# A change to a kernel

A Trainium2 kernel in Tile. Each change is traced through the code before it is run; then its result is given, and at the end why.

## The inputs

From the reference program:

~~~python
D_MODEL = 1024
BATCH = 1
SEQ = 2048
DEPTH = 1
GRID_W = 64
CTX_LEN = 256
N_DA_HEADS = 4
DA_HEAD_DIM = 64
DA_V_DIM = 2 * DA_HEAD_DIM
QK_WIDTH = N_DA_HEADS * 2 * DA_HEAD_DIM
ATTN_WIDTH = N_DA_HEADS * DA_V_DIM
N_FOURIER_GROUPS = 4
FOURIER_GROUP_DIM = 128
FOURIER_WIDTH = N_FOURIER_GROUPS * FOURIER_GROUP_DIM
MIX_WIDTH = ATTN_WIDTH + FOURIER_WIDTH
IN_PROJ_WIDTH = 2 * QK_WIDTH + ATTN_WIDTH + FOURIER_WIDTH
ROPE_THETA = 10000.0
ROPE_AXIS_DIM = DA_HEAD_DIM // 2
Q_BLOCK = 128
N_GROUPS = 4
EXPERTS_PER_GROUP = 8
N_EXPERTS = N_GROUPS * EXPERTS_PER_GROUP
TOP_K = 2
D_EXPERT = 512
MOE_BLOCK = 128
N_MOD = 6
EPS = 1e-6
kernel_name = 'hybrid_diffattn_fnet_hmoe_dit_block'
_drawn_inputs = setup_inputs
def setup_inputs(seed: int = 0) -> dict:
    key = jax.random.key(seed)
    ks = jax.random.split(key, 24)
    f32 = jnp.float32
    nrm = lambda k, shape, std: jax.random.normal(k, shape, f32) * std
    L = DEPTH
    return {
        'x': nrm(ks[0], (BATCH, SEQ, D_MODEL), 1.0),
        'c': nrm(ks[1], (BATCH, D_MODEL), 1.0),
        'ctx': nrm(ks[2], (BATCH, CTX_LEN, D_MODEL), 1.0),
        'c_ctx': nrm(ks[3], (D_MODEL,), 1.0),
        'w_ada': nrm(ks[4], (L, D_MODEL, N_MOD * D_MODEL), 0.5 * D_MODEL ** -0.5),
        'b_ada': nrm(ks[5], (L, N_MOD * D_MODEL), 0.02),
        'g_mix_norm': 1.0 + nrm(ks[6], (L, D_MODEL), 0.02),
        'g_ffn_norm': 1.0 + nrm(ks[7], (L, D_MODEL), 0.02),
        'w_in': nrm(ks[8], (L, D_MODEL, IN_PROJ_WIDTH), D_MODEL ** -0.5),
        'lambda_q1': nrm(ks[9], (L, DA_HEAD_DIM), 0.1),
        'lambda_k1': nrm(ks[10], (L, DA_HEAD_DIM), 0.1),
        'lambda_q2': nrm(ks[11], (L, DA_HEAD_DIM), 0.1),
        'lambda_k2': nrm(ks[12], (L, DA_HEAD_DIM), 0.1),
        'g_subln': 1.0 + nrm(ks[13], (L, DA_V_DIM), 0.02),
        'w_fourier': nrm(ks[14], (L, N_FOURIER_GROUPS, FOURIER_GROUP_DIM, FOURIER_GROUP_DIM), FOURIER_GROUP_DIM ** -0.5),
        'w_out': nrm(ks[15], (L, MIX_WIDTH, D_MODEL), MIX_WIDTH ** -0.5),
        'w_router_group': nrm(ks[16], (L, D_MODEL, N_GROUPS), D_MODEL ** -0.5),
        'b_router_group': nrm(ks[17], (L, N_GROUPS), 0.01),
        'w_router_expert': nrm(ks[18], (L, D_MODEL, N_EXPERTS), D_MODEL ** -0.5),
        'b_router_expert': nrm(ks[19], (L, N_EXPERTS), 0.01),
        'w_gate': nrm(ks[20], (L, N_EXPERTS, D_MODEL, D_EXPERT), D_MODEL ** -0.5),
        'w_up': nrm(ks[21], (L, N_EXPERTS, D_MODEL, D_EXPERT), D_MODEL ** -0.5),
        'w_down': nrm(ks[22], (L, N_EXPERTS, D_EXPERT, D_MODEL), D_EXPERT ** -0.5),
        'g_final': 1.0 + nrm(ks[23], (D_MODEL,), 0.02),
    }
def setup_inputs(seed=0):
    import zlib
    import numpy as np
    out = dict(_drawn_inputs(seed))
    spreads = {}
    factors = {'ctx': 2.986,
     'g_mix_norm': 7.957,
     'g_ffn_norm': 4.597,
     'lambda_q1': 8.0,
     'lambda_k1': 8.0,
     'lambda_q2': 4.203,
     'lambda_k2': 7.792,
     'g_subln': 8.0,
     'b_router_group': 8.0,
     'b_router_expert': 8.0,
     'g_final': 2.912}
    for name, (base, spread) in spreads.items():
        noise = np.random.default_rng([zlib.crc32(name.encode()), seed]).standard_normal(out[name].shape)
        drawn = base * np.exp(spread * noise) if base else spread * noise
        out[name] = __import__('jax').numpy.asarray(drawn.astype(out[name].dtype))
    for name, factor in factors.items():
        out[name] = (out[name] * factor).astype(out[name].dtype)
    return out
~~~

## The kernel

This version passes the check below. Parts that the changes do not touch are left out, as marked.

~~~python
import math
from contextlib import ExitStack
import numpy as np
import concourse.bass as bass
import concourse.tile as tile
from concourse import mybir
from concourse.masks import make_identity
F32 = mybir.dt.float32
F32R = mybir.dt.float32r
I32 = mybir.dt.int32
AF = mybir.ActivationFunctionType
OP = mybir.AluOpType
AX = mybir.AxisListType
PSUM = bass.MemoryType.PSUM
N, D, NC = 2048, 1024, 256
NT, ND = N // 128, D // 128
# ... lines 17 to 20 left out
NE, NG, EG, DE = 32, 4, 8, 512
# ... lines 22 to 61 left out
def split(nc, hi, lo, src):
    nc.scalar.activation(hi, src, AF.Copy)
    nc.vector.tensor_sub(lo, src, hi.bitcast(F32))
# ... lines 65 to 70 left out
    nc.gpsimd.tensor_tensor(out, out, G.mhalf, op=OP.pow)
def bcast(ap, parts=128):
    return bass.AP(tensor=ap.tensor, offset=ap.offset, ap=[[0, parts]] + list(ap.ap))
def stage_ada(tc, A, G, pool, pa, P):
    nc = tc.nc
    with tc.tile_pool(name="boot", bufs=8, reuse_waits="tile") as boot, \
            tc.tile_pool(name="pb", bufs=4, space=PSUM, reuse_waits="tile") as pb:
        def load(src, j):
            out = []
            for u in range(2):
                out.append(boot.tile([128, 4, 512], F32, name="boot"))
                nc.sync.dma_start(out[u], src[u * 512:(u + 1) * 512, j * 512:(j + 1) * 512]
                                  .rearrange("(t p) n -> p t n", p=128))
            return out
# ... lines 85 to 88 left out
        key = load(A["w_in"][0], 1)
# ... lines 90 to 101 left out
        rows = {}
        def products(j):
            rows[j] = pb.tile([2, 512], F32, name="pmod")
# ... lines 105 to 115 left out
        def total(j):
            acc, rows[j] = rows[j], pb.tile([2, 512], F32, name="pmod")
# ... lines 118 to 134 left out
        G.mod = pool.tile([128, 2 * ND, 2], F32, name="mod")
        nc.vector.tensor_add(G.mod, p, gb[:, :2 * ND, None].to_broadcast([128, 2 * ND, 2]))
        G.gs = pool.tile([128, ND, 2], F32, name="gs")
        nc.vector.tensor_scalar(G.gs, G.mod[:, ND:, :], 1.0, math.sqrt(D), op0=OP.add, op1=OP.mult)
        nc.vector.tensor_mul(G.gs, G.gs, gb[:, 2 * ND:, None].to_broadcast([128, ND, 2]))
def stage_in(tc, A, S, G, wp, raw, P, first):
    nc = tc.nc
    with ExitStack() as ctx:
        wk = ctx.enter_context(tc.tile_pool(name="wk", bufs=2, reuse_waits="tile"))
        pt = ctx.enter_context(tc.tile_pool(name="pt", bufs=2, space=PSUM, reuse_waits="tile"))
        pm = ctx.enter_context(tc.tile_pool(name="pm", bufs=5, space=PSUM, reuse_waits="tile"))
        wh, wl = P.wh, P.wl
# ... lines 147 to 154 left out
        def start(src, t, queue=nc.sync):
            x = wk.tile([128, D], F32, name="x")
            queue.dma_start(x, src[t * 128:(t + 1) * 128, :])
            ss = wk.tile([128, 3], F32, name="ss")
            for u in range(2):
                sq = wk.tile([128, 4, 128], F32, name="hf", bufs=1)
                nc.scalar.activation(sq.rearrange("p t n -> p (t n)"), x[:, u * 512:(u + 1) * 512], AF.Square,
                                     accum_out=ss[:, u:u + 1])
# ... lines 163 to 189 left out
            rt = wk.tile([128, 2, DH], F32, name="rt")
# ... lines 191 to 216 left out
        def store(p, i):
            z = halves(128)
            split(nc, z[:, 0], z[:, 1], p)
            nc.sync.dma_start(S.v[:, i].rearrange("x p v -> p x v"), z.bitcast(F32))
# ... lines 221 to 243 left out
        order = [b * 4 + t for t in range(4) for b in range(4)]
        tiles = [(A["ctx"][0], t, 1) for t in range(2)] + [(A["x"][0], t, 0) for t in order]
# ... lines 246 to 343 left out
def stage_attn(tc, A, S, G, kv, head, q0, late):
# ... lines 345 to 359 left out
    with ExitStack() as outer, ExitStack() as ctx:
        sm = outer.enter_context(tc.tile_pool(name="sm", bufs=4, reuse_waits="tile"))
        ep = outer.enter_context(tc.tile_pool(name="ep", bufs=2, reuse_waits="tile"))
        ps = outer.enter_context(tc.tile_pool(name="aps", bufs=2, space=PSUM, reuse_waits="tile"))
        oe = outer.enter_context(tc.tile_pool(name="oe", bufs=1, reuse_waits="tile"))
        oc = outer.enter_context(tc.tile_pool(name="oc", bufs=1, reuse_waits="tile"))
        late.manual.enter_context(tc.manual_schedule())
        at = ctx.enter_context(tc.tile_pool(name="at", bufs=8, reuse_waits="tile"))
        wk = ctx.enter_context(tc.tile_pool(name="awk", bufs=2, reuse_waits="tile"))
        P = Out(tc, A, S, G, kv, ep, oe, ps)
        P.sm, P.late = sm, late
        KV, Q, E, ST, AT, O = {}, {}, {}, {}, {}, {}
# ... lines 372 to 374 left out
        def load_q(g):
            Q[g] = sm.tile([128, 2, 2, 256], F32R, name="q", bufs=3)
            load_queries(nc, S, Q[g], g)
        def score(i, c):
# ... lines 379 to 394 left out
            nc.vector.tensor_scalar(E[i][m][:, c * CH:(c + 1) * CH].rearrange("p (u k) -> p u k", u=2), p[:, :, :hw],
                                    -SC, None, op0=OP.mult, op1=OP.min,
                                    accum_out=st[:, 3 * m + c:3 * m + c + 1])
# ... lines 398 to 400 left out
        def expo(i, m, u):
# ... lines 402 to 404 left out
            nc.scalar.activation(e, e, AF.Exp, scale=-1.0, bias=st[:, 6 + m:7 + m],
                                 accum_out=st[:, 8 + 2 * u + m:9 + 2 * u + m])
# ... lines 407 to 418 left out
        def scale(i, c, engine):
            e = E[i][1][:, c * CH:(c + 1) * CH]
            w = ST[i][:, 17:18]
            if engine == "act":
                nc.scalar.activation(e, e, AF.Copy, scale=w)
            elif engine == "dve":
                nc.vector.tensor_scalar(e, e, w, None, op0=OP.mult)
            else:
                nc.gpsimd.tensor_mul(e, e, w.to_broadcast([128, CH]))
# ... lines 428 to 435 left out
            p = ps.tile([128, 3, 128], F32, name="tp", bufs=3)
# ... lines 437 to 462 left out
                t.p = ps.tile([128, 2], F32, name="tp", bufs=3)
# ... lines 464 to 469 left out
                t.p = ps.tile([128, 256], F32, name="tp", bufs=3)
# ... lines 471 to 485 left out
        def put(s, order, f, *a):
            at_slot.setdefault(s, []).append((order, f, a))
# ... lines 488 to 517 left out
        def early(t):
            if t == 0:
                P.load(t, *P.queries())
            elif t == 1:
                P.load(t, *(oe.tile([128, ND, 128], F32R, name=n) for n in ("oh", "ol")))
# ... lines 523 to 536 left out
        for step, slot in enumerate((3, 5, 11, 16, 21)):
# ... lines 538 to 546 left out
def attn_lambda(A, G, nc, t):
    v = t[:, :4 * DH].rearrange("p (i d) -> p i d", i=4)
    e, g, junk = t[:, 256:258], t[:, 258:259], t[:, 320:384]
# ... lines 550 to 553 left out
    for i in range(2):
        nc.vector.scalar_tensor_tensor(junk, v[:, 2 * i], 1.0, v[:, 2 * i + 1], op0=OP.mult, op1=OP.mult,
                                       accum_out=e[:, i:i + 1])
    nc.scalar.activation(e, e, AF.Exp)
    G.lam = G.pool.tile([128, 1], F32, name="lam")
    nc.vector.tensor_scalar(G.lam, e[:, 1:2], e[:, 0:1], -0.2, op0=OP.subtract, op1=OP.add)
    G.gsub = G.pool.tile([128, 1], F32, name="gsub")
# ... lines 561 to 584 left out
class Spectra:
    def __init__(self, tc, A, S, kv):
        self.nc, self.A, self.S, self.kv = tc.nc, A, S, kv
        self.wh, self.wl = {}, {}
# ... lines 589 to 594 left out
    def room(self, name):
        if name[1] not in "AB":
            return self.wp.tile([128, ND, 512], F32R, name=name)
        t = kv_tile(self.kv, name)
        self.spare[name] = t[:2, ND * 512:]
        return t[:, :ND * 512].rearrange("p (t n) -> p t n", t=ND)
# ... lines 601 to 610 left out
        A, nc = self.A, self.nc
# ... lines 612 to 627 left out
        self.rows, self.sign = self.spare["kA"], self.spare["vA"]
# ... lines 629 to 637 left out
def stage_fourier(tc, A, S, G, wp, raw, P):
    nc = tc.nc
    T, F, pair, cw = P.T, P.F, P.pair, P.cw
    with ExitStack() as ctx:
        tb = ctx.enter_context(tc.tile_pool(name="ftb", bufs=1, reuse_waits="tile"))
        wk = ctx.enter_context(tc.tile_pool(name="fwk", bufs=2, reuse_waits="tile"))
        ps = ctx.enter_context(tc.tile_pool(name="fps", bufs=6, space=PSUM, reuse_waits="tile"))
        pu = ctx.enter_context(tc.tile_pool(name="fpu", bufs=1, space=PSUM, reuse_waits="tile"))
        rows, odd = P.rows, P.sign
# ... lines 647 to 651 left out
        R, last = {}, {}
        def spectrum(x, g):
# ... lines 654 to 665 left out
            if x == 0:
                nc.tensor.matmul(p, rows[:, gs], odd, start=False, stop=True)
                pl = pu.tile([128, 2], F32, name="pl")
                for n in range(4):
                    for y, f in enumerate((fh, fl)):
                        nc.tensor.matmul(pl, f[:, n, gs], sign[:, n // 2, :], start=n + y == 0, stop=n == 3 and y == 1)
                last[g] = tb.tile([128, 1], F32, name="last", bufs=4)
                nc.vector.tensor_copy(last[g], pl[:, 0:1])
            split(nc, R[x][0][:, g, :], R[x][1][:, g, :], p)
        def mix(par, g):
            uv = []
            for x in range(2):
                p = ps.tile([128, 512], F32, name="pf")
                rh, rl = R[par + 2 * x]
                mm3(nc, p, cw[x].h[:, g, :], cw[x].l[:, g, :], rh[:, g, :], rl[:, g, :], True, True)
                uv.append(p)
# ... lines 682 to 689 left out
            if par == 0:
                pl = pu.tile([128, 2], F32, name="pl2")
                nc.tensor.matmul(pl[:, 0:1], cw[0].h[:, g, :].bitcast(F32), last[g], start=True, stop=False)
                nc.tensor.matmul(pl[:, 0:1], cw[0].l[:, g, :].bitcast(F32), last[g], start=False, stop=True)
# ... lines 694 to 713 left out
        for g in range(H):
            spectrum(3, g)
            if g:
                mix(1, g - 1)
        mix(1, H - 1)
    return head, q
# ... lines 720 to 725 stand in the diff
        self.tc, self.A, self.S, self.G, self.ps = tc, A, S, G, ps
        self.kv, self.ep, self.oe = kv, ep, oe
        self.L, self.raw, self.w = {}, {}, {}
    def weights(self, j, step):
        nc = self.tc.nc
        if step == 0:
# ... lines 732 to 738 left out
        u = step - 1
# ... lines 740 to 746 left out
        split(nc, h[:, u], l[:, u], self.raw[j][:, u])
    def shared(self, step):
        nc, S = self.tc.nc, self.S
        if step == 0:
# ... lines 751 to 753 left out
        elif step == 1:
            self.x = {u: self.raw[1][:, u] for u in range(2)}
        elif step == 2:
            self.sh2, self.x[2] = (self.raw[2][:, u] for u in range(2))
            nc.sync.dma_start(self.sh2, bcast(S.mod[0, D:2 * D]))
        elif step == 3:
            gf, self.x[3] = (self.raw[3][:, u] for u in range(2))
            nc.sync.dma_start(gf, bcast(self.A["g_ffn_norm"][0]))
            nc.vector.tensor_scalar(self.g2, self.g2, 1.0, math.sqrt(D), op0=OP.add, op1=OP.mult)
            nc.vector.tensor_mul(self.g2, self.g2, gf)
# ... lines 764 to 769 left out
    def load(self, t, h, l):
        nc = self.tc.nc
        L = self.L[t] = K()
        L.h, L.l, L.p = h, l, {}
        ts = slice(t * 128, (t + 1) * 128)
        nc.sync.dma_start(h.bitcast(F32), self.S.mh[:, :, ts].rearrange("c p n -> p c n"))
        nc.sync.dma_start(l.bitcast(F32), self.S.ml[:, :, ts].rearrange("c p n -> p c n"))
    def load_x(self, t):
        L = self.L[t]
        L.x = self.x[t % 4]
        self.tc.nc.sync.dma_start(L.x, self.A["x"][0, t * 128:(t + 1) * 128, :])
    def project(self, t, g):
        L = self.L[t]
        c, d = divmod(g, ND)
        if d == 0:
            L.p[c] = self.ps.tile([128, 2, 512], F32, name="s")[:, 0, :]
# ... lines 786 to 789 left out
    def constants(self, wp, rt):
        A, S, G = self.A, self.S, self.G
        nc = self.tc.nc
        self.wr = wp.tile([128, ND, NG + NE], F32, name="wr")
        nc.scalar.dma_start(self.wr[:, :, :NG], A["w_router_group"][0].rearrange("(t p) g -> p t g", p=128))
        nc.scalar.dma_start(self.wr[:, :, NG:], A["w_router_expert"][0].rearrange("(t p) g -> p t g", p=128))
        self.br = wp.tile([128, NG + NE], F32, name="br")
        for src, a, n in ((A["b_router_group"], 0, NG), (A["b_router_expert"], NG, NE)):
# ... lines 798 to 800 left out
        none = wp.tile([128, fill], I32, name="none")
# ... lines 802 to 804 left out
        def iota(shape, name, pattern, base=0, mult=0, pool=wp):
            ti = rt.tile(shape, I32, name="ti", bufs=1)
            nc.gpsimd.iota(ti, pattern=pattern, base=base, channel_multiplier=mult)
            tf = pool.tile(shape, F32, name=name)
# ... lines 809 to 812 left out
        dif = iota([128, 128], "dif", [[1, 128]], mult=-1, pool=rt)
        self.tri = wp.tile([128, 128], F32, name="tri")
        nc.vector.tensor_scalar(self.tri, dif, 0.0, None, op0=OP.is_gt)
        self.low = wp.tile([NE, NE], F32, name="low")
        nc.vector.tensor_scalar(self.low, dif[:NE, :NE], 0.0, None, op0=OP.is_lt)
        nc.vector.tensor_copy(G.before, self.tri[:NE, :NE])
        nc.vector.tensor_scalar(G.rk, dif[:NE, 0:1], -1.0, None, op0=OP.mult)
# ... lines 820 to 825 stand in the diff
    def residual(self, t, c):
        nc, L = self.tc.nc, self.L[t]
        cs = slice(c * 512, (c + 1) * 512)
        nc.vector.tensor_mul(L.p[c], L.p[c], self.gt1[:, cs])
        nc.vector.tensor_add(L.x[:, cs], L.p[c], L.x[:, cs])
    def squares(self, t, c):
        nc, L = self.tc.nc, self.L[t]
        if c == 0:
            L.h2 = self.wk.tile([128, D], F32, name="h2")
            L.ss = self.rt.tile([128, 3], F32, name="ss")
        cs = slice(c * 512, (c + 1) * 512)
        nc.scalar.activation(L.h2[:, cs], L.x[:, cs], AF.Square, accum_out=L.ss[:, c:c + 1])
    def norm(self, t):
        nc, L = self.tc.nc, self.L[t]
        ts = slice(t * 128, (t + 1) * 128)
        r = L.ss[:, 2:3]
        nc.vector.tensor_scalar(r, L.ss[:, 0:1], L.ss[:, 1:2], D * EPS, op0=OP.add, op1=OP.add)
        nc.gpsimd.tensor_tensor(r, r, self.G.mhalf, op=OP.pow)
        nc.scalar.dma_start(self.S.x1[ts, :], L.x)
        for c in range(2):
            cs = slice(c * 512, (c + 1) * 512)
            nc.vector.scalar_tensor_tensor(L.h2[:, cs], L.x[:, cs], r, self.g2[:, cs], op0=OP.mult, op1=OP.mult)
            nc.vector.tensor_add(L.h2[:, cs], L.h2[:, cs], self.sh2[:, cs])
        nc.scalar.dma_start(self.S.h2[ts, :], L.h2)
    def turn(self, t, u):
        nc, L = self.tc.nc, self.L[t]
        if u == 0:
            L.t = self.wk.tile([128, ND, 128], F32, name="hT")
        p = self.ps.tile([128, 4, 128], F32, name="tp", bufs=3)
# ... lines 855 to 858 left out
    def logits(self, t):
        nc, L = self.tc.nc, self.L[t]
        L.pl = self.ps.tile([128, NG + NE], F32, name="po", bufs=1)
        for d in range(ND):
            nc.tensor.matmul(L.pl, L.t[:, d, :], self.wr[:, d, :], start=d == 0, stop=d == ND - 1)
    def route(self, t):
        nc, rt, L = self.tc.nc, self.rt, self.L[t]
        lg = rt.tile([128, NG + NE], F32, name="lg")
        nc.vector.tensor_add(lg, L.pl, self.br)
        gl = lg[:, :NG]
        def first(vals, n, name, off=None):
            m = rt.tile([128, 1], F32, name=name + "m")
            nc.vector.tensor_reduce(m, vals, axis=AX.X, op=OP.max)
            w = rt.tile([128, n], F32, name=name + "w", bufs=3)
            nc.vector.scalar_tensor_tensor(w, vals, m, self.left[:, NE - n:], op0=OP.is_equal, op1=OP.mult)
            i = rt.tile([128, 1], F32, name=name + "i")
            nc.vector.tensor_reduce(i, w, axis=AX.X, op=OP.max)
            if off is None:
                nc.vector.tensor_scalar(w, w, i, None, op0=OP.is_equal)
            else:
                nc.vector.tensor_scalar(w, w, i, off, op0=OP.not_equal, op1=OP.mult)
            return m, w
# ... lines 881 to 893 left out
        L.oh = (o1, o2)
        L.both = rt.tile([128, NE], F32, name="both", bufs=3)
# ... lines 896 to 900 left out
        L.ex, L.gsum = ex, gsum
    def gates(self, t):
        nc, rt, L = self.tc.nc, self.rt, self.L[t]
        den = rt.tile([128, 1], F32, name="den")
        nc.vector.scalar_tensor_tensor(den, L.ex, 1.0, L.gsum, op0=OP.add, op1=OP.mult)
        L.pk = rt.tile([128, 2, 2], F32, name="pk", bufs=3)
# ... lines 907 to 909 left out
    def places(self, t):
        nc, rt, G, L = self.tc.nc, self.rt, self.G, self.L[t]
        L.pp = self.ps.tile([128, NE], F32, name="tp", bufs=3)
        nc.tensor.matmul(L.pp, G.ones, G.total, start=True, stop=False)
        nc.tensor.matmul(L.pp, self.tri, L.both, start=False, stop=True)
# ... lines 915 to 918 left out
        for c in range(2):
            jk = rt.tile([128, NE], F32, name="jk")
            nc.vector.scalar_tensor_tensor(jk, L.oh[c], 1.0, ad, op0=OP.mult, op1=OP.mult, accum_out=dst[:, c:c + 1])
        L.at = rt.tile([128, 2], I32, name="dsti")
        nc.vector.tensor_copy(L.at, dst)
    def enter(self, t):
        nc, L = self.tc.nc, self.L[t]
        for c in range(2):
            nc.gpsimd.indirect_dma_start(
                out=self.S.list, out_offset=bass.IndirectOffsetOnAxis(ap=L.at[:, c:c + 1], axis=0),
                in_=L.pk[:, c, :].bitcast(I32), in_offset=None)
    def lead(self):
        nc, G, rt = self.tc.nc, self.G, self.rt
        p = self.ps.tile([1, NE], F32, name="tp", bufs=3)
        nc.tensor.matmul(p, G.ones[:, 0:1], G.total, start=True, stop=True)
        m = rt.tile([1, 2], F32, name="lm")
        nc.vector.tensor_reduce(m[:, 0:1], p, axis=AX.X, op=OP.max)
        w = rt.tile([1, NE], F32, name="lw")
        nc.vector.scalar_tensor_tensor(w, p, m[:, 0:1], self.left[0:1, :], op0=OP.is_equal, op1=OP.mult)
        nc.vector.tensor_reduce(m[:, 1:2], w, axis=AX.X, op=OP.max)
        self.extra = rt.tile([1, NE], F32, name="extra")
        nc.vector.tensor_scalar(self.extra, w, m[:, 1:2], 4.0 * N, op0=OP.is_equal, op1=OP.mult)
        nc.vector.tensor_scalar(G.lead, m[:, 1:2], -1.0, float(NE), op0=OP.mult, op1=OP.add)
        G.first = nc.values_load(G.lead, engines=(mybir.EngineType.Pool, mybir.EngineType.SP),
                                 min_val=0, max_val=NE - 1)
        G.pieces = [load_weights(nc, self.A, G.raw, G.first, m, c) for c in range(2) for m in "gu"]
    def ranks(self):
        nc, G, rt = self.tc.nc, self.G, self.rt
        p = self.ps.tile([NE, NE + 4], F32, name="po", bufs=1)
# ... lines 948 to 955 left out
        gt = rt.tile([NE, NE], F32, name="gt")
        eq = rt.tile([NE, NE], F32, name="eq")
        rank = rt.tile([NE, 1], F32, name="rank")
        nc.vector.scalar_tensor_tensor(eq, cnt[:, :NE], col, self.low, op0=OP.is_equal, op1=OP.mult)
        nc.vector.scalar_tensor_tensor(gt, cnt[:, :NE], col, eq, op0=OP.is_gt, op1=OP.add)
        nc.vector.tensor_reduce(rank, gt, axis=AX.X, op=OP.add)
# ... lines 962 to 969 stand in the diff
        self.G.raw = self.late.enter_context(self.tc.tile_pool(name="mraw", bufs=4, side="right", reuse_waits="tile"))
        def load(t):
            if t % 3 == 2:
                self.load(t, *self.third)
            elif t % 3 == 1:
                self.load(t, *(self.oe.tile([128, ND, 128], F32R, name=n) for n in ("oh", "ol")))
            else:
                self.load(t, *self.queries())
            self.load_x(t)
# ... lines 979 to 988 left out
        end = NT - 1
        for t in range(NT):
            late = max(t + 1, ready)
            g = 4 if t + 1 < ready else 10
            side.setdefault((late, g), []).append(lambda t=t: self.turn(t, 0))
            side.setdefault((late, g + 2), []).append(lambda t=t: self.turn(t, 1))
            late, g = (ready, 14) if t + 2 == ready else (t + 2, 2)
            side.setdefault((late, g), []).append(lambda t=t: routed(t))
            late, g = (ready + 1, 6) if t + 2 == ready else (t + 2, 13)
            side.setdefault((late, g), []).append(lambda t=t: self.places(t))
            side.setdefault((late, 16), []).append(lambda t=t: self.enter(t))
        side.setdefault((end, 1), []).append(self.lead)
        load(ready + 1)
        for t in range(ready):
            finish(t)
        for t in range(ready, NT):
            if t + 2 < NT:
                load(t + 2)
# ... lines 1007 to 1035 left out
def overflow(tc, G, rt, ps):
    nc = tc.nc
    def psum(shape):
        return ps.tile([128, 4, 128], F32, name="mt").rearrange("p a b -> p (a b)")[:shape[0], :shape[1]]
    pc = psum([NE, 2])
    nc.tensor.matmul(pc, G.perm, G.two, start=True, stop=True)
# ... lines 1042 to 1050 left out
    step = rt.tile([NE, 1], F32, name="step")
    for r in range(1, NE):
        if CAPS[r - 1] > CAPS[r]:
            nc.vector.tensor_scalar(step, G.rk, float(r), float(CAPS[r - 1] - CAPS[r]), op0=OP.is_lt, op1=OP.mult)
            nc.vector.tensor_add(cap, cap, step)
# ... lines 1056 to 1058 left out
    nc.vector.tensor_scalar(t, jf, 128.0, over, op0=OP.mult, op1=OP.is_lt)
    nb = rt.tile([NE, 1], F32, name="nb")
    nc.vector.tensor_reduce(nb, t, axis=AX.X, op=OP.add)
# ... lines 1062 to 1071 left out
    nc.vector.tensor_scalar(a, jf, st[:, 0:1], None, op0=OP.is_ge)
# ... lines 1073 to 1075 left out
    nc.vector.tensor_scalar(r, jf, st[:, 0:1], 128.0, op0=OP.subtract, op1=OP.mult)
    lrow = rt.tile([NE, 1], F32, name="lrow")
    nc.vector.scalar_tensor_tensor(lrow, ec[:, 0:1], float(ROWS), cap, op0=OP.mult, op1=OP.add)
    nc.vector.scalar_tensor_tensor(r, r, lrow, a, op0=OP.add, op1=OP.mult)
# ... lines 1080 to 1086 left out
def load_weights(nc, A, pool, e, m, c):
    kt, w = (4, 512) if m == "d" else (ND, 256)
    src = A[{"g": "w_gate", "u": "w_up", "d": "w_down"}[m]][0][bass.ds(e, 1)]
    t = pool.tile([128, kt, w], F32, name="mraw")
    nc.sync.dma_start(t, src.rearrange("e (t p) n -> p (e t) n", p=128)[:, :, c * w:(c + 1) * w])
    return t
class Final:
    def __init__(self, tc, A, S, G, out, wp, wk, ahead):
        self.tc, self.A, self.S, self.G, self.out = tc, A, S, G, out
        self.rooms = {"mraw": (G.raw, 4), "wh": (wp, ahead + 2), "wl": (wp, ahead + 1)}
        self.wk = wk
        self.x = {}
    def room(self, name):
        pool, bufs = self.rooms[name]
        return pool.tile([128, 2, D], F32, name=name, bufs=bufs)
    def load(self, i, name):
        t = self.room(name)
# ... lines 1104 to 1192 stand in the diff
    with ExitStack() as ctx:
        wp = ctx.enter_context(tc.tile_pool(name="mwp", bufs=AHEAD + 2, reuse_waits="tile"))
        wk = ctx.enter_context(tc.tile_pool(name="mwk", bufs=2, reuse_waits="tile"))
        one = ctx.enter_context(tc.tile_pool(name="mone", bufs=1, reuse_waits="tile"))
        pu = ctx.enter_context(tc.tile_pool(name="mpu", bufs=2, space=PSUM, reuse_waits="tile"))
        py = ctx.enter_context(tc.tile_pool(name="mpy", bufs=2, space=PSUM, reuse_waits="tile"))
        pt = ctx.enter_context(tc.tile_pool(name="mpt", bufs=2, space=PSUM, reuse_waits="tile"))
        gt2 = one.tile([128, D], F32, name="gt2")
        nc.scalar.dma_start(gt2, bcast(S.mod[0, 3 * D:4 * D]))
        xt = [one.tile([128, D], F32, name=f"mx{i}") for i in range(3)]
        for x in xt:
            nc.gpsimd.memset(x, 0.0)
        def load(e, m, c):
            return load_weights(nc, A, G.raw, e, m, c)
        def high(raw):
            W = K()
            W.raw, W.h = raw, wp.tile(list(raw.shape), F32R, name="wh")
            return W
        def parts(W, u, which):
            k = W.raw.shape[1] // 2
# ... lines 1213 to 1216 left out
            if u == 0:
                W.l = wp.tile(list(W.raw.shape), F32R, name="wl", bufs=AHEAD + 1)
# ... lines 1219 to 1224 left out
        def block(e, cap):
            B = K()
            B.e, B.cap, B.last = e, cap, False
            B.rows = [128] if cap == 128 else [128, cap - 128]
            return B
        def entries(B, row, queue=nc.gpsimd):
            B.idx = []
            for b, n in enumerate(B.rows):
                i = wk.tile([128, 2], I32, name="idx", bufs=10)
                queue.dma_start(i[:n], S.list[bass.ds(row + b * 128, n), :])
                B.idx.append(i)
        def gather(B, tiles):
            B.x = tiles
            for x, i, n in zip(tiles, B.idx, B.rows):
                nc.gpsimd.indirect_dma_start(
                    out=x[:n], out_offset=None, in_=S.h2,
                    in_offset=bass.IndirectOffsetOnAxis(ap=i[:n, 0:1], axis=0),
                    bounds_check=N - 1, oob_is_err=False)
# ... lines 1243 to 1253 left out
        def up(B, w):
            wh, wl = w.h, w.l
# ... lines 1256 to 1281 left out
        def gated(B, c, p):
# ... lines 1283 to 1292 left out
            split(nc, B.h[:, 2 * c:2 * c + 2, :], B.l[:, 2 * c:2 * c + 2, :], a)
        def turn_a(B, c):
            if B.cap == 128:
# ... lines 1296 to 1298 left out
                split(nc, B.h[:, 2 * c:2 * c + 2, :], B.l[:, 2 * c:2 * c + 2, :], p[:, :2, :])
        def down(B, w, c):
            wh, wl = w.h, w.l
            if c == 0:
                B.y = [wk.tile([128, D], F32, name="my") for _ in B.rows]
            cs = slice(c * 512, (c + 1) * 512)
            ps = {}
            def some(b, n, u):
                if u == 0:
                    ps[b] = py.tile([128, 512], F32, name="py")
                ts = slice(b * 128, b * 128 + n)
                for f in range(2 * u, 2 * u + 2):
                    mm3(nc, ps[b][:n], B.h[:, f, ts], B.l[:, f, ts], wh[:, f, :], wl[:, f, :], f == 0, f == 3)
                if u == 1 and B.last:
                    nc.vector.scalar_tensor_tensor(B.y[b][:n, cs], ps[b][:n], B.idx[b][:n, 1:2].bitcast(F32),
                                                   gt2[:n, cs], op0=OP.mult, op1=OP.mult)
                elif u == 1:
                    nc.scalar.activation(B.y[b][:n, cs], ps[b][:n], AF.Copy, scale=B.idx[b][:n, 1:2].bitcast(F32))
            return [lambda b=b, n=n, u=u: some(b, n, u) for b, n in enumerate(B.rows) for u in range(2)]
        def scatter(B):
            for b, n in enumerate(B.rows):
                if not B.last:
                    nc.gpsimd.tensor_mul(B.y[b][:n], B.y[b][:n], gt2[:n])
                nc.gpsimd.indirect_dma_start(
# ... lines 1323 to 1329 stand in the diff
        order = [o for o in order if 0 <= o[0] < NE]
        where = {o: j for j, o in enumerate(order)}
        L = dict(enumerate(G.pieces))
        B, W = {0: block(G.first, CAPS[0])}, {}
        done = [len(L), PRE, PRE]
        def expert(k):
            if k not in B:
                r = ranks[k]
                e = nc.values_load(G.order[0:1, r:r + 1], engines=(mybir.EngineType.Pool, mybir.EngineType.SP),
                                   min_val=0, max_val=NE - 1)
                B[k] = block(e, CAPS[r])
                B[k].last = k >= NE - 2
            return B[k]
        def ahead(j):
            while done[0] <= min(j, len(order) - 1):
                k, m, c = order[done[0]]
                L[done[0]] = load(expert(k).e, m, c)
                done[0] += 1
        def weights(*o):
            j = where[o]
# ... lines 1350 to 1352 left out
            for x, dist in ((0, far), (1, max(far - 1, 1))):
                while done[1 + x] <= min(j + dist, len(order) - 1):
                    if x == 0:
                        W[done[1]] = high(L.pop(done[1]))
                    jobs += [lambda w=W[done[1 + x]], u=u, x=x: parts(w, u, x) for u in range(2)]
                    done[1 + x] += 1
            jobs = [jobs[0::2], jobs[1::2] + plan.pop(j, [])]
            return W.pop(j), jobs
        def slot(main, jobs, side=()):
            side = list(side)
            for x, f in enumerate(main):
# ... lines 1364 to 1367 left out
                if x >= 1 and side:
                    side.pop(0)()
            while side:
                side.pop(0)()
        def first(k):
            entries(expert(k), B[k].e * ROWS)
        def fetch(k):
            gather(B[k], xt[2:] if B[k].cap == 128 else xt[:2])
        plan = {}
# ... lines 1377 to 1379 left out
        for j in range(PRE):
            W[j] = high(L.pop(j))
            for x in range(4):
                parts(W[j], x // 2, x % 2)
        nc.sync.dma_start(S.hold, xt[0][0:1, 0:1])
        first(1)
        fetch(1)
        first(2)
        for f in turn(B[0]):
# ... lines 1389 to 1395 stand in the diff
                slot(main, jobs, [lambda: turn_a(B[k - 1], 1)] if k else ())
                w, jobs = weights(k, "u", 0)
                gate(B[k], p)
                p, main = up(B[k], w)
                slot(main, jobs)
                gated(B[k], 0, p)
            elif k:
                turn_a(B[k - 1], 1)
            side = turn(B[k + 1]) if k + 1 < NE else []
            if k:
                for c in range(2):
                    w, jobs = weights(k - 1, "d", c)
# ... lines 1408 to 1414 stand in the diff
            if k + 2 < NE:
                fetch(k + 2)
            if k + 3 < NE:
                first(k + 3)
            if k < NE:
                w, jobs = weights(k, "g", 1)
                p, main = up(B[k], w)
                slot(main, jobs, [lambda: turn_a(B[k], 0)] + side)
                w, jobs = weights(k, "u", 1)
                gate(B[k], p)
# ... lines 1425 to 1433 stand in the diff
                row = nc.values_load(G.over[0:1, 1, bass.ds(i, 1)], min_val=0, max_val=(NE - 1) * ROWS + ROWS - 128)
                b = block(e, 128)
                entries(b, row)
                gather(b, xt[2:])
                for f in turn(b):
                    f()
                def run(parts):
                    for f in parts:
                        f()
                for c in range(2):
                    p, main = up(b, both(load(e, "g", c)))
                    run(main)
                    gate(b, p)
                    p, main = up(b, both(load(e, "u", c)))
                    run(main)
                    gated(b, c, p)
                    turn_a(b, c)
                for c in range(2):
                    run(down(b, both(load(e, "d", c)), c))
                scatter(b)
# ... lines 1454 to 1461 stand in the diff
    G.pool = const
    G.ident = const.tile([128, 128], F32, name="ident")
    make_identity(nc, G.ident)
    G.ones = const.tile([128, 128], F32, name="ones")
    nc.vector.memset(G.ones, 1.0)
    G.mhalf = const.tile([128, 1], F32, name="mhalf")
    nc.vector.memset(G.mhalf, -0.5)
    G.total = const.tile([128, NE], F32, name="total")
    G.order = const.tile([1, NE], I32, name="order")
    G.over = const.tile([1, 2, OVMAX], I32, name="over")
    G.perm = const.tile([NE, NE], F32, name="perm")
    G.before = const.tile([NE, NE], F32, name="before")
    G.two = const.tile([NE, 2], F32, name="two")
    G.rk = const.tile([NE, 1], F32, name="rk")
    G.lead = const.tile([1, 1], I32, name="lead")
    G.nover = const.tile([1, 1], I32, name="nover")
    return G
def body(tc, A, out):
    nc = tc.nc
    S = K()
    def dram(name, shape, dt=F32):
        return nc.dram_tensor(name, shape, dt, kind="Internal").ap()
    S.q, S.k = dram("q", [2, H, 2 * DH, N]), dram("k", [2, H, 2 * DH, KT * 128])
    S.v = dram("v", [2, KT, 128, 512])
    S.mh, S.ml = dram("mixh", [ND, 128, N]), dram("mixl", [ND, 128, N])
    S.fd, S.frow = dram("fd", [4, 128, 2, 3, 512]), dram("frow", [1, 2, 512])
    S.mod = dram("mod_rows", [1, 4 * D])
    S.x1, S.h2 = dram("x1", [N, D]), dram("h2", [N, D])
    S.hold = dram("hold", [1, 1])
    S.list = dram("list", [NE * ROWS, 2], I32)
    with tc.tile_pool(name="const", bufs=1) as const:
        G = mkconst(tc, const)
        late = ExitStack()
        late.manual = late.enter_context(ExitStack())
        with tc.tile_pool(name="kv", bufs=1, reuse_waits="tile") as kv:
            with tc.tile_pool(name="ada", bufs=1) as ada, ExitStack() as top:
                pa = top.enter_context(tc.tile_pool(name="pa", bufs=1, space=PSUM, reuse_waits="tile"))
                P = Spectra(tc, A, S, kv)
                first = top.enter_context(ExitStack())
                first.enter_context(tc.manual_schedule())
                stage_ada(tc, A, G, ada, pa, P)
                with tc.tile_pool(name="win", bufs=1, reuse_waits="tile") as wp, \
                        tc.tile_pool(name="raw", bufs=2, reuse_waits="tile") as raw:
                    P.wp, P.raw = wp, raw
                    stage_in(tc, A, S, G, wp, raw, P, first)
                    top.close()
                    head, q = stage_fourier(tc, A, S, G, wp, raw, P)
# ... lines 1509 to 1515 left out
def kernel(**inputs):
# ... lines 1517 to 1519 left out
    order = token_order()
# ... lines 1521 to 1524 left out
    for name, a in given.items():
        a = np.ascontiguousarray(a)
        arrays[f"in_{name}_dram"] = a
        aps[name] = nc.dram_tensor(f"in_{name}_dram", a.shape, mybir.dt.from_np(a.dtype), kind="ExternalInput").ap()
# ... lines 1529 to 1535 left out
~~~

## The check

Each version is built for the chip and then run in the instruction-level simulator with its race detector on. The run must end, and the outputs must be finite and agree with the reference within bounds. A version can fail by a data race, a semaphore race, a deadlock, NaN or inf, wrong values, a read of memory that it has not written, or a refusal by the build. The simulator fills memory that was never written with NaN and refuses most reads of bytes that still belong to an earlier tile. Tile gives a tile its slot at its first write; tiles of one tag take their slots in the order in which the code first writes them, while other ready work may be reordered; a deadlock over slots is found when the kernel is built.

## Change 1, to the kernel above

~~~diff
--- before.py
+++ after.py
@@ -720,6 +720,7 @@
 CAPS = [208] + [192] * 4 + [160] * 11 + [128] * 16
 ROWS = N + 128
 OVMAX = 32
+SWAP = 18
 NONE = 2 * N
 class Out:
     def __init__(self, tc, A, S, G, kv, ep, oe, ps):
@@ -820,6 +821,10 @@
         nc.vector.tensor_copy(G.two[:, 0:1], G.rk)
         self.j1 = wp.tile([NE, NE], F32, name="j1")
         nc.vector.tensor_scalar(self.j1, dif[:NE, :NE], G.rk, None, op0=OP.add)
+        self.group = wp.tile([NE, 1], F32, name="group")
+        nc.vector.tensor_scalar(self.group, G.rk, float(EG), None, op0=OP.is_ge)
+        for g in range(2, NG):
+            nc.vector.scalar_tensor_tensor(self.group, G.rk, float(g * EG), self.group, op0=OP.is_ge, op1=OP.add)
         self.ids = wp.tile([128, NT], I32, name="ids")
         nc.gpsimd.iota(self.ids, pattern=[[128, NT]], base=0, channel_multiplier=1)
         nc.vector.memset(G.total, 0.0)
@@ -962,8 +967,26 @@
         nc.vector.tensor_scalar(G.perm, self.j1, rank, None, op0=OP.is_equal)
         p = self.ps.tile([1, NE], F32, name="tp", bufs=3)
         nc.tensor.matmul(p, G.two[:, 0:1], G.perm, start=True, stop=True)
-        nc.vector.tensor_copy(G.order, p)
+        nc.vector.tensor_copy(G.order[:, :SWAP], p[:, :SWAP])
         nc.vector.tensor_copy(G.two[:, 1:2], cnt[:, NE + 1:NE + 2])
+        p = self.ps.tile([1, 2, NE], F32, name="tp", bufs=3)
+        nc.tensor.matmul(p[:, 0], G.two[:, 0:1], G.perm, start=True, stop=True)
+        nc.tensor.matmul(p[:, 1], self.group, G.perm, start=True, stop=True)
+        a, z = SWAP, NE - 1
+        o = rt.tile([1, 3, NE], F32, name="swap")
+        nc.vector.tensor_copy(o[:, :2], p)
+        w, s = o[:, 2, a:z], rt.tile([1, 2], F32, name="swaps")
+        nc.vector.scalar_tensor_tensor(w, o[:, 1, a:z], o[:, 1, z:], self.start[0:1, a:z],
+                                       op0=OP.not_equal, op1=OP.mult)
+        nc.vector.tensor_reduce(s[:, 0:1], w, axis=AX.X, op=OP.max)
+        nc.vector.tensor_scalar(w, w, s[:, 0:1], None, op0=OP.is_equal)
+        nc.vector.scalar_tensor_tensor(o[:, 1, a:z], w, 1.0, o[:, 0, a:z], op0=OP.mult, op1=OP.mult,
+                                       accum_out=s[:, 1:2])
+        nc.vector.tensor_scalar(w, w, o[:, 0, z - 1:z], None, op0=OP.mult)
+        nc.vector.tensor_sub(o[:, 1, a:z], o[:, 0, a:z], o[:, 1, a:z])
+        nc.vector.tensor_add(o[:, 0, a:z], o[:, 1, a:z], w)
+        nc.vector.tensor_copy(o[:, 0, z - 1:z], s[:, 1:2])
+        nc.vector.tensor_copy(G.order[:, a:], o[:, 0, a:])
     def tiles(self, ctx, ready):
         self.wk = ctx.enter_context(self.tc.tile_pool(name="owk", bufs=2, reuse_waits="tile"))
         self.rt = ctx.enter_context(self.tc.tile_pool(name="ort", bufs=2, reuse_waits="tile"))
@@ -1104,89 +1127,70 @@
         self.x[2 * i], self.x[2 * i + 1] = t[:, 0, :], t[:, 1, :]
         self.tc.nc.sync.dma_start(t, self.S.x1[i * 256:(i + 1) * 256, :].rearrange("(u p) d -> p u d", p=128))
         self.x[i, "pair"] = t
-    def square(self, x, key):
-        nc = self.tc.nc
+    def square(self, key):
+        x = self.x[key]
         n = x.shape[0]
-        ss = self.wk.tile([128, 3], F32, name="ess", bufs=20)[:n]
-        nc.scalar.activation(self.junk[:n], x, AF.Square, accum_out=ss[:, 0:1])
+        ss = self.r[key] = self.wk.tile([128, 3], F32, name="ess", bufs=20)[:n]
+        self.tc.nc.scalar.activation(self.junk[:n], x, AF.Square, accum_out=ss[:, 0:1])
+    def root(self, key):
+        nc, ss = self.tc.nc, self.r[key]
         nc.vector.tensor_scalar(ss[:, 1:2], ss[:, 0:1], 1.0 / D, EPS, op0=OP.mult, op1=OP.add)
-        nc.gpsimd.tensor_tensor(ss[:, 2:3], ss[:, 1:2], self.G.mhalf[:n], op=OP.pow)
-        self.r[key] = ss[:, 2:3]
-    def scale(self, x, key):
-        self.tc.nc.vector.scalar_tensor_tensor(x, x, self.r[key], self.gf[:x.shape[0]], op0=OP.mult, op1=OP.mult)
-    def first(self, t):
-        self.square(self.x[t], t)
-    def second(self, t):
-        self.scale(self.x[t], t)
-        if t % 2:
-            self.store(t // 2)
+        nc.gpsimd.tensor_tensor(ss[:, 2:3], ss[:, 1:2], self.G.mhalf[:ss.shape[0]], op=OP.pow)
+    def scale(self, key):
+        x = self.x[key]
+        self.tc.nc.vector.scalar_tensor_tensor(x, x, self.r[key][:, 2:3], self.gf[:x.shape[0]],
+                                               op0=OP.mult, op1=OP.mult)
+        if key in range(1, NT, 2):
+            self.store(key // 2)
     def store(self, i):
         self.tc.nc.sync.dma_start(self.out[0, i * 256:(i + 1) * 256, :].rearrange("(u p) d -> p u d", p=128),
                                   self.x[i, "pair"])
     def gather(self):
         nc = self.tc.nc
-        f30, f31 = self.room("wh"), self.room("wl")
-        self.f = [(self.B[0], b, n, f30[:n, b, :]) for b, n in enumerate(self.B[0].rows)]
-        self.f.append((self.B[1], 0, 128, f31[:, 0, :]))
-        for B, b, n, x in self.f:
+        for key, room in (("a", "wh"), ("b", "wl")):
+            x = self.x[key] = self.room(room)[:, 0, :]
             nc.gpsimd.indirect_dma_start(
                 out=x, out_offset=None, in_=self.S.x1,
-                in_offset=bass.IndirectOffsetOnAxis(ap=B.idx[b][:n, 0:1], axis=0),
+                in_offset=bass.IndirectOffsetOnAxis(ap=self.B[key].idx[0][:, 0:1], axis=0),
                 bounds_check=N - 1, oob_is_err=False)
-    def scatter(self, i):
-        B, b, n, x = self.f[i]
-        self.tc.nc.gpsimd.indirect_dma_start(
-            out=self.out[0, :self.rows], out_offset=bass.IndirectOffsetOnAxis(ap=B.idx[b][:n, 0:1], axis=0), in_=x,
-            in_offset=None, bounds_check=self.rows - 1, oob_is_err=False)
-    def plan(self, B30, B31, gt2, xt, where):
+    def add(self, key):
+        x, y = self.x[key], self.B[key].y[0]
+        self.tc.nc.vector.tensor_add(x, x, y)
+    def scatter(self):
         nc = self.tc.nc
-        self.B, self.gt2, self.r = (B30, B31), gt2, {}
+        done = []
+        for key in "ab":
+            done.append(nc.gpsimd.indirect_dma_start(
+                out=self.out[0], out_offset=bass.IndirectOffsetOnAxis(ap=self.B[key].idx[0][:, 0:1], axis=0),
+                in_=self.x[key], in_offset=None, bounds_check=N - 1, oob_is_err=False))
+        self.tc.declare_no_dep(done[1].ins, done[0].ins, reason="no token is in two groups")
+    def plan(self, a, b, xt, where):
+        nc = self.tc.nc
+        self.B, self.r = {"a": a, "b": b}, {}
         self.gf, self.junk = xt[0], xt[1]
-        self.rows = N - 256 * LATE
         nc.sync.dma_start(self.gf, bcast(self.A["g_final"]))
         j = where[NE - 1, "g", 0]
         plan = {}
         def put(k, f, *a):
             plan.setdefault(j + k, []).append(lambda: f(*a))
-        for i, (k, name) in enumerate(zip((0, 1, 2, 3, 4, 4, 4, 4), ROOMS)):
-            if i < NT // 2 - LATE:
-                put(k, self.load, i, name)
-        self.todo = []
-        for k, f, t in PLAN:
-            if k == 9:
-                self.todo.append((f, t))
-            else:
-                put(k, self.first if f == "A" else self.second, t)
-        put(7, self.gather)
+        for i, (k, name) in enumerate(((0, "mraw"), (1, "mraw"), (2, "mraw"), (3, "mraw"),
+                                       (4, "wh"), (4, "wh"), (4, "wl"), (4, "wl"))):
+            put(k, self.load, i, name)
+        put(4, self.gather)
+        for k, steps in enumerate(STEPS):
+            for step in steps.split():
+                f, key = step[0], step[1:]
+                f = {"Q": self.square, "R": self.root, "S": self.scale, "A": self.add}[f]
+                put(4 + k, f, int(key) if key.isdigit() else key)
+        self.todo = [f for k in sorted(plan) if k > where[NE - 1, "d", 1] for f in plan.pop(k)]
         return plan
-    def rest(self, scatter):
-        scatter(self.B[1])
-        y = self.B[1].y[0]
-        for f, t in self.todo:
-            if f == "A":
-                self.first(t)
-            elif f == "B":
-                self.second(t)
-            elif f == "L":
-                self.load(t, ROOMS[t])
-            elif f == "S":
-                self.scatter(t)
-            else:
-                x = self.f[t][3]
-                if f == "P":
-                    self.tc.nc.vector.tensor_add(x, x, y)
-                elif f == "Q":
-                    self.square(x, ("f", t))
-                else:
-                    self.scale(x, ("f", t))
-ROOMS = ("mraw",) * 4 + ("wh",) * 2 + ("wl",) * 2
-LATE = 2
-PLAN = [(4, "A", 0), (4, "A", 1), (5, "B", 0), (5, "A", 2), (5, "B", 1), (5, "A", 3), (6, "B", 2), (6, "A", 4),
-        (6, "B", 3), (6, "A", 5), (7, "B", 4), (7, "A", 6), (7, "B", 5), (7, "A", 7)]
-PLAN += [(9, f, t) for f, t in (("B", 6), ("A", 8), ("B", 7), ("A", 9), ("L", 6), ("L", 7), ("B", 8), ("A", 10),
-                                ("B", 9), ("A", 11), ("Q", 0), ("B", 10), ("Q", 1), ("B", 11), ("P", 2), ("R", 0), ("Q", 2),
-                                ("R", 1), ("S", 0), ("S", 1), ("R", 2), ("S", 2), ("A", 12), ("A", 13),
-                                ("B", 12), ("A", 14), ("B", 13), ("A", 15), ("B", 14), ("B", 15))]
+    def rest(self):
+        for f in self.todo:
+            f()
+        self.scatter()
+STEPS = ("Q0 Q1", "R0 R1 Q2 Q3", "S0 R2 R3 Q4 Q5", "S1 S2 R4 R5 Q6 Q7",
+         "Aa S3 R6 R7 Q8 Q9 Ab S4 S5 Qa R8 R9 Qb S6 S7 Ra Q10 Q11 Sa Rb S8 S9 R10 R11 Sb Q12 Q13 S10 S11 "
+         "R12 R13 Q14 Q15 S12 S13 R14 R15 S14 S15")
 def stage_moe(tc, A, S, G, late, out):
     nc = tc.nc
     AHEAD, EARLY, PRE = 5, 7, 4
@@ -1323,7 +1327,7 @@
                     out=S.x1, out_offset=bass.IndirectOffsetOnAxis(ap=B.idx[b][:n, 0:1], axis=0), in_=B.y[b][:n],
                     in_offset=None, bounds_check=N - 1, oob_is_err=False, compute_op=OP.add)
         final = Final(tc, A, S, G, out, wp, wk, AHEAD)
-        ranks = [r for i in range(NE // 2) for r in (i, i + NE // 2)]
+        ranks = [r for i in range(NE // 2 - 2) for r in (i, i + NE // 2)] + [NE // 2 - 2, NE // 2 - 1, NE - 2, NE - 1]
         order = []
         for k in range(NE + 1):
             order += [(k, "g", 0), (k, "u", 0), (k - 1, "d", 0), (k - 1, "d", 1), (k, "g", 1), (k, "u", 1)]
@@ -1389,7 +1393,7 @@
             f()
         for k in range(NE + 1):
             if k == NE - 1:
-                plan = final.plan(B[k - 1], B[k], gt2, xt, where)
+                plan = final.plan(B[k - 1], B[k], xt, where)
             if k < NE:
                 w, jobs = weights(k, "g", 0)
                 p, main = up(B[k], w)
@@ -1408,7 +1412,7 @@
                     m = (len(side) + 1) // 2 if c == 0 else len(side)
                     slot(down(B[k - 1], w, c), jobs, side[:m])
                     side = side[m:]
-                if k < NE:
+                if not B[k - 1].last:
                     scatter(B[k - 1])
             if k:
                 next(later, None)
@@ -1425,9 +1429,12 @@
                 p, main = up(B[k], w)
                 slot(main, jobs)
                 gated(B[k], 1, p)
-        final.rest(scatter)
+        final.rest()
         late.manual.close()
         n = nc.values_load(G.nover[0:1, 0:1], min_val=0, max_val=OVMAX)
+        with tc.If(n > 0):
+            for k in (NE - 2, NE - 1):
+                scatter(B[k])
         with tc.If(n > 0):
             with tc.For_i(0, n, 1) as i:
                 e = nc.values_load(G.over[0:1, 0, bass.ds(i, 1)], min_val=0, max_val=NE - 1)
@@ -1454,8 +1461,9 @@
             for i in range(NT // 2):
                 final.load(i, "mraw")
                 for t in (2 * i, 2 * i + 1):
-                    final.first(t)
-                    final.second(t)
+                    final.square(t)
+                    final.root(t)
+                    final.scale(t)
 def mkconst(tc, const):
     nc = tc.nc
     G = K()
~~~

### Trace

1. The diff, in order.
 - `SWAP = 18` is new.
 - `constants` adds `self.group`, [32,1] in `wp`.
 - `ranks` copies `G.order` in two parts. It adds a PSUM tile [1,2,32] under tag "tp" and `rt` tiles "swap" [1,3,32] and "swaps" [1,2], then exchanges two entries of the order.
 - `Final` is rewritten. All eight `load`s move into the plan, two gathers go to slot j+4, `STEPS` replaces `PLAN`, and `scatter` has a `declare_no_dep`.
 - `ranks` in `stage_moe` ends in 14, 15, 30, 31. Scatters of `last` blocks are skipped, then done under `tc.If(n > 0)`.
 - The overflow tail calls `square`, `root` and `scale`.

2. `self.group`: `G.rk` is `-dif[:NE, 0:1]`, the partition number e. The first op gives e>=8. The loop over g=2,3 adds e>=16 and e>=24, so e=7 gives 0, e=8 gives 1, e=31 gives 3. `G.rk` is written above these lines. The operands are [32,1] in SBUF and start at partition 0 on VectorE.

3. Two matmuls into one bank: both `p[:, 0]` and `p[:, 1]` use `start=True`. Could the second destroy the first? The Trainium skill's PSUM page says that `first_mm` clears bits over the bank and not data. The first group is already complete, and the columns are disjoint. `G.perm[e,r]` is one-hot, so the rows hold expert and group per rank.

4. The exchange: a=18, z=31. `w` is (group[18..30] != group[31]) times `self.start[0:1, 18:31]`. Could no candidate exist? A group has 8 experts, so at most 7 of these 13 share the group of rank 31, and at least 6 differ.
 - `self.start` is defined in a left-out line. The choice needs distinct nonzero values there, and that cannot be read from the print.
 - The one-hot `w` times the ids gives s1, the chosen id. The accumulator sums, as in the dot products of `attn_lambda`.
 - Then o1 = o0 - w*o0, o0 = o1 + w*o0[30], o0[30] = s1.
 - Choosing position 30 itself writes its own id back. Choosing 25 puts id30 at 25 and id25 at 30. Both are permutations.
 - The scalar `o[:, 1, z:]` is position 31, outside the overwritten 18..30, and its only reader comes before that overwrite.

5. Do capacities still hold? `CAPS[16:]` are all 128, so any exchange in 18..30 leaves every cap. `overflow` uses `G.perm`, which is untouched. Each expert's cap by its old rank equals its cap by its new position.

6. The order list: i=0..13 gives (0,16)...(13,29), 28 entries, then 14, 15, 30, 31. All 32 ranks appear once. k=28 and 29 have cap 160, and k=30 and 31 have cap 128, each with one row block, so `idx[0]` and `y[0]` cover them.

7. Two blocks of one size now follow each other, so they share `xt`. `fetch(29)` at k=27 writes `xt[:2]`, which B[28] uses. Is B[28] already turned? `side = turn(B[28])` is emptied by c=1, where m is `len(side)`, before `fetch(k + 2)`. The tracked WAR then orders the gather. B[31] into `xt[2]` after B[30] at k=29 goes likewise. The lines of `turn` and `up` that allocate the transposed x are left out. A tag per size with one buffer would matter there, but none is visible and the pool's default is two.

8. "my" has two slots. B[28] takes two tiles and B[29] two, whose first writes wait for `scatter(B[28])`, emitted at k=29 before `down(B[29])` at k=30. `scatter(B[29])` follows at k=30. B[30] and B[31] then take one slot each and keep them until `add`. No later "my" appears before the overflow loop, so no cycle forms here.

9. Plan positions: with j=(31,g,0), j+2 and j+3 are (30,d,0/1), j+4 and j+5 are (31,g/u,1), and j+6 and j+7 are (31,d,0/1). `STEPS` occupies j+4..j+8, and only j+8 goes into `todo`. `Aa` and `Ab` lie in j+8, after both `down`s. `gather` at j+4 follows `scatter(B[29])`, the last addition to `S.x1` on this path, so it reads x1 without y30 and y31, which `add` then supplies once each.

10. Slots at j+4: do the extra rooms deadlock?
 - "wh" has 7. Pieces j+4..j+7 hold four, which leaves three for loads 4 and 5 and gather a.
 - "wl" has 6. Four are live, loads 6 and 7 take two, and gather b must wait for piece j+4's low part.
 - That part's readers are the TensorE matmuls of (31,g,1), some perhaps emitted after the gather. They need B[31]'s turned x, weights already split, and PSUM freed by `gate` of g0. None of these is Pool work behind the gather.
 - Pool's next visible items are the `pow`s of j+5, so the wait ends. The distance variable `far` is left out. The bufs `AHEAD + 2` and `AHEAD + 1` fit these counts.
 - "mraw" keeps its former four loads at j..j+3.

11. Steps by key: every Q, R, S for 0..15 occurs in that order, and each even S precedes its odd S, where `store` fires on `key in range(1, NT, 2)`. A string key is not in that range. a runs Aa Qa Ra Sa, and b likewise. "ess" needs 18 of 20. Gathered rows with out-of-range ids keep old finite weight data, and `bounds_check=N - 1` on the output scatter skips them. The removed `gather` had unwritten rows of the same sort in the same tags, and that version's full-height `square` passed.

12. Stores against scatters on `out`: the scatters come after every `store` in code and overlap them in DRAM, so Tile's WAW tracking orders them. The edge dropped is between the two scatters only. Can a token be in both? The ids differ in group by step 4, and the stated reason is that no token is in two groups. The routing lines visible set `gl` and define `first`, while the selection of group and expert is left out. Padding ids are out of bounds. The addresses written are therefore disjoint.

13. Overflow: `tc.If(n > 0)` scatters y30 and y31 into `S.x1` before the loop, which replaces the skipped scatters. Both y already carry `gt2`, and `scatter` skips the multiplication for `last`. Neither `add` nor the main path alters y or `idx`. With n = 0 the main path's rows stand; with n > 0 the tail recomputes all of them.

14. Weighing: no certain fault was found. The riskiest access is the unordered pair of output scatters, closed by the group exchange of step 4. Next come gather b's slot wait, which ends by step 10, and the unseen tile tags of step 7. The forecast is a pass, with the remaining doubt on the race detector's view of the pair and on slots.

Verdict before the run: it passes the check (chance of passing: 69 in 100).

### Result

The version passed the check.

## Why change 1 passed

A near version deadlocked:

~~~text
DeadlockException: Deadlock detected!
Tile my_24791 (needed by I-24571, BassTileLoopBlock from kernel.py::1438) is waiting for a slot of tag 'my' (without tag= or offset=, a tile's tag is its name) of pool 'mwk' (bufs=2); all of that tag's slots are held by my_24293, my_24426.
If the tiles on a line above must be live at the same time, raise bufs= for their tag or give some of them another tag.
  line 1537, in kernel: with tile.TileContext(nc) as tc:
~~~

From that version to this one:

~~~diff
--- before.py
+++ after.py
@@ -1436,4 +1436,5 @@
             for k in (NE - 2, NE - 1):
                 scatter(B[k])
+        with tc.If(n > 0):
             with tc.For_i(0, n, 1) as i:
                 e = nc.values_load(G.over[0:1, 0, bass.ds(i, 1)], min_val=0, max_val=NE - 1)
~~~

The place that could most easily break is the hand-over of the two "my" slots to the overflow loop. `B[NE - 2]` and `B[NE - 1]` have cap 128, so each takes one "my" tile. Their last printed readers are `scatter(B[k])` under `with tc.If(n > 0):`, not `add`. The loop then calls `down(b, ...)`, which needs "my" again, in a pool with `bufs=2`.

The line that keeps it right is the second `with tc.If(n > 0):`, directly above `with tc.For_i(0, n, 1) as i:`. It closes the block holding the scatters before the loop's block opens, so both tiles can be released between the two.

The near version lacks only that line, so the loop stood inside the same block as the scatters. Its message says the `BassTileLoopBlock` waits for a slot of tag 'my' of pool 'mwk' (bufs=2), all held by my_24293 and my_24426, most likely these two `y` tiles.

The rule comes from the message read with the one-line difference: a loop in the same `If` could not take the slots of tiles that are written before that `If` and whose last readers stand in it. That the release waits for the end of the `If` is the likely mechanism; the message does not state it.

On a chip. No chip run of this version is shown, and a pass in the simulator leaves that open.

The trace in hindsight. The outcome was reached without closing the real risk. Step 8 is false: "keep them until `add`". Under `with tc.If(n > 0):`, `scatter(B[k])` also reads both `y` tiles, so the two slots are held until that block. Step 8 then stops at "before the overflow loop", exactly where the near version deadlocked. Step 13 checks values there and not slots, and step 14 ranks other places as riskiest.

The other counts recompute: 28 entries, at least 6 candidates, 7 "wh", 6 "wl", 18 "ess".

Steps 4 (`self.start`), 7 (tags of `turn`), 10 (`far`) and 12 (expert selection) rest on left-out lines. The pass settles, for the checked run, the doubts about gather b's slot and the unordered scatter pair.

To carry over. When a change adds a conditional block whose instructions are the last readers of tiles, and a loop after it needs the same tag, count that tag's slots and check that the block ends before the loop begins.
